# A change to a kernel

A Trainium2 kernel in Tile for eight cores. Each change is traced through the code before it is run; then its result is given, and at the end why.

## The inputs

From the reference program:

~~~python
D_MODEL = 1024
BATCH = 1
SEQ = 2048
DEPTH = 1
CHUNK = 64
D_MIX = D_MODEL
D_LRU = D_MIX // 2
D_ATTN = D_MIX - D_LRU
HEAD_DIM = 64
N_ATTN_HEADS = D_ATTN // HEAD_DIM
LRU_BLOCKS = 8
LRU_BLOCK_W = D_LRU // LRU_BLOCKS
CONV_W = 4
LRU_C = 8.0
Q_BLOCK = 128
N_IN = 2 * D_LRU + 4 * D_ATTN + N_ATTN_HEADS
DEEPNORM_ALPHA = (2.0 * DEPTH) ** 0.25
DEEPNORM_BETA = (8.0 * DEPTH) ** -0.25
LN_EPS = 1e-5
NEG_INF = -1e30
kernel_name = "hymba_rglru_fox_adaln_deepnorm"
_first_inputs = setup_float32
_narrow_inputs = setup_float32
~~~

The reference program's inputs, by name, type and shape, before any split over the cores:

~~~text
x: bfloat16 [1, 2048, 1024]
c: bfloat16 [1, 1024]
w_ada: bfloat16 [1, 1024, 3072]
b_ada: bfloat16 [1, 3072]
w_in: bfloat16 [1, 1024, 3080]
b_fgate: bfloat16 [1, 8]
conv_w: bfloat16 [1, 4, 512]
conv_b: bfloat16 [1, 512]
w_gate_a: bfloat16 [1, 8, 64, 64]
b_gate_a: bfloat16 [1, 512]
w_gate_x: bfloat16 [1, 8, 64, 64]
b_gate_x: bfloat16 [1, 512]
lru_lambda: bfloat16 [1, 512]
norm_lru: bfloat16 [1, 512]
norm_attn: bfloat16 [1, 512]
w_out: bfloat16 [1, 1024, 1024]
ln_gain: bfloat16 [1, 1024]
ln_bias: bfloat16 [1, 1024]
~~~

## The kernel

This version passes the check below.

~~~python
import contextlib
import math
from concourse import mybir, bass
from concourse.libnrt import PhysicalAddress, get_dma_mask_from_physical, logical_to_physical_core_id
AF = mybir.ActivationFunctionType
OP = mybir.AluOpType
AX = mybir.AxisListType
ET = mybir.EngineType
ALL = ("core_a", "core_b", "hbm")
NEG = -1e30
ALPHA = 2.0 ** 0.25
EPS = 1e-5
def input_shard_spec():
    return {
        "x": (None, ALL, None),
        "w_ada": (None, None, ALL),
        "b_ada": (None, ALL),
        "conv_w": (None, None, ALL),
        "conv_b": (None, ALL),
        "w_gate_a": (None, ALL, None, None),
        "b_gate_a": (None, ALL),
        "w_gate_x": (None, ALL, None, None),
        "b_gate_x": (None, ALL),
        "lru_lambda": (None, ALL),
        "norm_lru": (None, ALL),
        "norm_attn": (None, ALL),
    }
def kernel(tc, ins, outs):
    nc = tc.nc
    bf = mybir.dt.bfloat16
    f32 = mybir.dt.float32
    out = outs[0]
    G = [list(range(8))]
    V, S, P, T = nc.vector, nc.scalar, nc.gpsimd, nc.tensor
    with (
        tc.sbuf_pool(name="big", bufs=1) as big,
        tc.sbuf_pool(name="work", bufs=2) as work,
        tc.psum_pool(name="ps", bufs=2) as ps,
    ):
        every = [big.tile([128, 8, 8, 64], bf, name=f"every{j}") for j in range(4)]
        modall = big.tile([128, 8, 3], f32, name="modall")
        lfc = big.tile([128, 8, 2], f32, name="lfc")
        rml = big.tile([128, 8, 66], f32, name="rml")
        rma = [big.tile([64, 8, 128], bf, name=f"rma{t}") for t in range(2)]
        rsa = [big.tile([128, 8, 1], f32, name=f"rsa{t}") for t in range(2)]
        gath = [big.tile([128, 8, 1024], bf, name=f"gath{t}") for t in range(2)]
        def build(cc, order):
            s_ev, s_mod, s_lf, s_l, s_a, s_s, s_g = (
                cc.sems[0:4], cc.sems[4], cc.sems[5], cc.sems[6], cc.sems[7:9], cc.sems[9:11], cc.sems[11:19])
            def bcast(dst, src, sem, **kw):
                inc = cc.remote_dma_broadcast_einops(dst, src, remote_sem=sem, **kw)
                cc.wait_inc(sem, inc, acquire=[dst])
            S.preload_act_table_set("silu_and_others")
            cst = big.tile([8, 128], bf, name="cst")
            nc.sync.dma_start(out=cst[:], in_=ins["c"][0].rearrange("(k p) -> k p", k=8))
            xt = [big.tile([128, 1024], bf, name=f"xt{t}") for t in range(2)]
            nc.sync.dma_start(out=xt[0][:], in_=ins["x"][0, 0:128, :])
            wada = work.tile([128, 8, 384], bf, name="wada", tag="E", bufs=1)
            nc.sync.dma_start(out=wada[:], in_=ins["w_ada"][0].rearrange("(k p) n -> p k n", k=8))
            badas = big.tile([1, 384], bf, name="badas")
            nc.sync.dma_start(out=badas[:], in_=ins["b_ada"][:, :])
            nc.sync.dma_start(out=xt[1][:], in_=ins["x"][0, 128:256, :])
            pid = nc.sync.partition_id()
            wr = [big.tile([128, 8, 2, 64], bf, name=f"wr{m}") for m in range(3)]
            def load_w(m):
                for g in range(2):
                    src = ins["w_in"][0, :, bass.ds(pid * 64 + 512 * (2 * m + g), 64)]
                    nc.sync.dma_start(out=wr[m][:, :, g, :], in_=src.rearrange("(k p) f -> p k f", k=8))
            load_w(1)
            load_w(0)
            ident = big.tile([128, 128], bf, name="ident")
            P.memset(ident[:], 0.0)
            P.affine_select(out=ident[:], in_=ident[:], compare_op=OP.not_equal, fill=1.0, base=0,
                            pattern=[[-1, 128]], channel_multiplier=1)
            mhalf = big.tile([128, 8], f32, name="mhalf")
            P.memset(mhalf[:], -0.5)
            warm = big.tile([128, 512], bf, name="warm")
            V.memset(warm[:], 0.5)
            onesb = big.tile([128, 128], bf, name="onesb")
            V.memset(onesb[:], 1.0)
            onesf = big.tile([128, 128], f32, name="onesf")
            V.memset(onesf[:], 1.0)
            tiny = big.tile([128, 1], f32, name="tiny")
            V.memset(tiny[:], 1e-37)
            lnh = big.tile([128, 1], f32, name="lnh")
            V.memset(lnh[:], math.log(0.5))
            eps = big.tile([128, 1], f32, name="eps")
            V.memset(eps[:], EPS)
            zerob = big.tile([128, 128], bf, name="zerob")
            V.memset(zerob[:], 0.0)
            bones = big.tile([128, 2], bf, name="bones")
            V.memset(bones[:], 0.0)
            V.memset(bones[0:64, 0:1], 1.0)
            V.memset(bones[64:128, 1:2], 1.0)
            mones = big.tile([3, 128], bf, name="mones")
            V.memset(mones[:], -1.0)
            identf = big.tile([128, 128], f32, name="identf")
            P.tensor_copy(identf[:], ident[:])
            wf = big.tile([128, 8, 8], bf, name="wf")
            def keep_warm(n):
                pw = ps.tile([128, 2, 512], f32, name="pw", tag="w")
                for i in range(n):
                    T.matmul(pw[:, i % 2, :], onesb[:], warm[:], start=True, stop=True)
            cact = work.tile([8, 128], bf, name="cact")
            S.activation(cact[:], cst[:], AF.Silu)
            pc = ps.tile([128, 512], f32, name="pc", tag="pv")
            T.transpose(pc[:, 0:4].bitcast(bf), cact[:], ident[0:8, 0:8])
            cT = big.tile([128, 8], bf, name="cT")
            V.tensor_copy(cT[:], pc[:, 0:4].bitcast(bf))
            keep_warm(2)
            rs_, ag_ = [], []
            def ln_stats(t):
                st = work.tile([128, 2, 6], f32, name="st")
                for hh in range(2):
                    V.bn_stats(st[:, hh, :], xt[t][:, 512 * hh:512 * hh + 512])
                ag = work.tile([128, 2], f32, name="ag")
                V.bn_aggr(ag[:], st[:].rearrange("p a b -> p (a b)"))
                ve = work.tile([128, 1], f32, name="ve")
                V.tensor_scalar(ve[:], ag[:, 1:2], EPS, None, OP.add)
                rs = work.tile([128, 1], f32, name="rs")
                P.tensor_tensor(rs[:], ve[:], mhalf[:, 0:1], OP.pow)
                rs_.append(rs)
                ag_.append(ag)
            mine = [big.tile([128, 2, 8, 64], bf, name=f"mine{t}") for t in range(2)]
            def ln_apply(t):
                return ln_flip(ln_norm(t))
            def ln_norm(t):
                xh = work.tile([128, 1024], bf, name="xh", tag="xh", bufs=3)
                V.tensor_scalar(xh[:], xt[t][:], ag_[t][:, 0:1], rs_[t][:], OP.subtract, OP.mult)
                return xh
            def ln_flip(xh):
                pTs = []
                for kh in range(2):
                    pT = ps.tile([128, 2, 512], f32, name="pT", tag="w")[:, 0, :]
                    pTb = pT[:, 0:256].bitcast(bf).rearrange("p (k t) -> p k t", k=4)
                    for k in range(4):
                        kt = 4 * kh + k
                        T.transpose(pTb[:, k, :], xh[:, 128 * kt:128 * kt + 128], ident[:])
                    pTs.append(pTb.rearrange("p k (j t) -> p j k t", j=2))
                return pTs
            def ln_evac(t, pTs):
                V.tensor_copy(mine[t][:, :, 0:4, :], pTs[0])
                S.copy(mine[t][:, :, 4:8, :], pTs[1])
            def gather(t):
                for j in range(2):
                    bcast(every[2 * t + j][:], mine[t][:, j], s_ev[2 * t + j], repeat="R p k t -> S p R k t")
            ln_stats(0)
            pT0 = ln_apply(0)
            pm = ps.tile([128, 512], f32, name="pm", tag="pv")
            for i in range(3):
                for k in range(8):
                    T.matmul(pm[:, i:i + 1], wada[:, k, 128 * i:128 * i + 128], cT[:, k:k + 1],
                             start=(k == 0), stop=False)
                T.matmul(pm[:, i:i + 1], badas[:, 128 * i:128 * i + 128], onesb[0:1, 0:1],
                         start=False, stop=True)
            modc = big.tile([128, 3], f32, name="modc")
            V.tensor_copy(modc[:], pm[:, 0:3])
            keep_warm(8)
            bcast(modall[:], modc[:], s_mod, repeat="R p f -> S p R f")
            mod = modall[:].rearrange("p r i -> p (r i)")
            ln_evac(0, pT0)
            gather(0)
            P.memset(wf[:, 0, 0:1], 0.0)
            P.memset(wr[2][:, 0, 0, 0:1], 0.0)
            nc.sync.dma_start(out=wf[:], in_=ins["w_in"][0, :, 3072:3080].rearrange("(k p) f -> p k f", k=8))
            load_w(2)
            ln_stats(1)
            scl = big.tile([128, 8], f32, name="scl")
            V.tensor_scalar(scl[:], mod[:, 8:16], 1.0, None, OP.add)
            shb = big.tile([128, 8], bf, name="shb")
            V.tensor_copy(shb[:], mod[:, 0:8])
            wm = [big.tile([128, 8, 128], bf, name=f"wm{m}") for m in range(3)]
            bcol = big.tile([128, 3], f32, name="bcol")
            def modulate(m):
                for k in range(8):
                    V.tensor_scalar(wm[m][:, k, :], wr[m][:, k].rearrange("p g f -> p (g f)"), scl[:, k:k + 1], None,
                                    OP.mult)
            def wbias(m):
                pb = ps.tile([128, 512], f32, name="pb", tag="pv")
                for k in range(8):
                    T.matmul(pb[:, 0:1], wr[m][:, k].rearrange("p g f -> p (g f)"),
                             shb[:, k:k + 1], start=(k == 0), stop=(k == 7))
                V.tensor_copy(bcol[:, m:m + 1], pb[:, 0:1])
            qa = big.tile([128, 2048], bf, name="qa")
            ka = big.tile([128, 2048], bf, name="ka")
            xrB = big.tile([128, 1027], bf, name="xrB")
            sz = big.tile([128, 1024], bf, name="sz")
            vza = big.tile([128, 2048], bf, name="vza")
            def tok(ap, j):
                return ap.rearrange("p (r j t) -> p r j t", j=4, t=64)[:, :, j, :]
            def inproj_steps(j, m):
                pj = ps.tile([128, 512], f32, name="pj", **(dict(tag="s") if m < 2 else dict(tag="pv")))
                for k in range(8):
                    T.matmul(pj[:], wm[m][:, k, :], every[j][:, :, k, :], start=(k == 0), stop=(k == 7))
                    if k % 2 and k < 7:
                        yield
                pv3 = pj[:].rearrange("p (r t) -> p r t", r=8)
                if m == 0:
                    for h in range(2):
                        sl = slice(64 * h, 64 * h + 64)
                        V.tensor_scalar(tok(xrB[sl, 3:1027], j), pv3[0:64, 4 * h:4 * h + 4, :], bcol[0:64, 0:1], None,
                                        OP.add)
                    for h in range(2):
                        sl = slice(64 * h, 64 * h + 64)
                        S.activation(tok(sz[sl, :], j), pv3[64:128, 4 * h:4 * h + 4, :], AF.Silu,
                                     bias=bcol[64:128, 0:1])
                elif m == 1:
                    V.tensor_scalar(tok(qa[0:64, :], j), pv3[0:64], bcol[0:64, 1:2], 0.125, OP.add, OP.mult)
                    V.tensor_scalar(tok(ka[0:64, :], j), pv3[64:128], bcol[64:128, 1:2], None, OP.add)
                else:
                    S.activation(tok(vza[0:64, :], j), pv3[0:64], AF.Identity, bias=bcol[0:64, 2:3])
                    S.activation(tok(vza[64:128, :], j), pv3[64:128], AF.Silu, bias=bcol[64:128, 2:3])
            def inproj(j, m):
                for _ in inproj_steps(j, m):
                    pass
            modulate(1)
            wbias(1)
            xh1 = ln_norm(1)
            first = inproj_steps(0, 1)
            for _ in range(3):
                next(first)
            pT1 = ln_flip(xh1)
            ln_evac(1, pT1)
            next(first, None)
            gather(1)
            modulate(0)
            wbias(0)
            inproj(1, 1)
            triU = big.tile([128, 128], f32, name="triU")
            P.affine_select(out=triU[:], in_=onesf[:], compare_op=OP.is_ge, fill=0.0, base=0,
                            pattern=[[1, 128]], channel_multiplier=-1)
            maskqk = big.tile([128, 128], bf, name="maskqk")
            P.affine_select(out=maskqk[:], in_=zerob[:], compare_op=OP.is_ge, fill=NEG, base=0,
                            pattern=[[-1, 128]], channel_multiplier=1)
            maskkq = big.tile([128, 128], bf, name="maskkq")
            P.affine_select(out=maskkq[:], in_=zerob[:], compare_op=OP.is_ge, fill=NEG, base=0,
                            pattern=[[1, 128]], channel_multiplier=-1)
            wga = big.tile([128, 128], bf, name="wga")
            wgx = big.tile([128, 128], bf, name="wgx")
            P.memset(wga[:], 0.0)
            P.memset(wgx[:], 0.0)
            P.memset(qa[64:128, :], 0.0)
            P.memset(ka[64:128, :], 1.0)
            P.memset(xrB[0:64, 0:3], 0.0)
            bfg = big.tile([128, 8], bf, name="bfg")
            nc.sync.dma_start(out=bfg[:], in_=ins["b_fgate"][0].partition_broadcast(128))
            prow = big.tile([10, 2, 64], bf, name="prow")
            nc.sync.dma_start(out=prow[0:4, 0, :], in_=ins["conv_w"][0])
            for i, n in enumerate(["conv_b", "b_gate_a", "b_gate_x", "lru_lambda", "norm_lru", "norm_attn"]):
                nc.sync.dma_start(out=prow[4 + i:5 + i, 0, :], in_=ins[n][:, :])
            for h in range(2):
                sl = slice(64 * h, 64 * h + 64)
                nc.sync.dma_start(out=wga[sl, sl], in_=ins["w_gate_a"][0, 0])
                nc.sync.dma_start(out=wgx[sl, sl], in_=ins["w_gate_x"][0, 0])
            nc.sync.dma_start(out=qa[64:67, :], in_=mones[:].unsqueeze(1).to_broadcast([3, 16, 128]))
            P.tensor_copy(prow[:, 1, :], prow[:, 0, :])
            wfm = big.tile([128, 8, 8], bf, name="wfm")
            V.tensor_tensor(wfm[:], wf[:], scl[:].unsqueeze(2).to_broadcast([128, 8, 8]), OP.mult)
            inproj(0, 0)
            lfo = big.tile([128, 8, 2], f32, name="lfo")
            pf = ps.tile([128, 512], f32, name="pf", tag="pv")
            for k in range(8):
                T.matmul(pf[:, 16:24], shb[:, k:k + 1].to_broadcast([128, 128]), wf[:, k, :],
                         start=(k == 0), stop=(k == 7), skip_group_check=True)
            for t in range(2):
                for j in range(2):
                    for k in range(8):
                        T.matmul(pf[64 * j:64 * j + 64, 8 * t:8 * t + 8], mine[t][:, j, k, :], wfm[:, k, :],
                                 start=(k == 0), stop=(k == 7), skip_group_check=True)
            fz = work.tile([128, 2, 8], f32, name="fz")
            bff = work.tile([128, 8], f32, name="bff")
            V.tensor_tensor(bff[:], pf[:, 16:24], bfg[:], OP.add)
            V.tensor_tensor(fz[:], pf[:, 0:16].rearrange("p (t h) -> p t h", t=2),
                            bff[:].unsqueeze(1).to_broadcast([128, 2, 8]), OP.add)
            fab = work.tile([128, 2, 8], f32, name="fab")
            V.scalar_tensor_tensor(fab[:], fz[:], -1.0, fz[:], OP.mult, OP.max)
            S.preload_act_table_set("natural_log_exp_and_others")
            S.activation(fab[:], fab[:], AF.Exp, scale=-1.0)
            S.activation(fab[:], fab[:], AF.Ln, bias=1.0)
            V.scalar_tensor_tensor(lfo[:].rearrange("p h t -> p t h"), fz[:], 0.0, fab[:], OP.min, OP.subtract)
            bcast(lfc[:], lfo[:], s_lf, rearrange="R p S t -> S p R t")
            inproj(2, 1)
            pp = ps.tile([128, 512], f32, name="pp", tag="pv")
            T.transpose(pp[:, 0:5].bitcast(bf), prow[:].rearrange("r h c -> r (h c)"), ident[0:10, 0:10])
            pcol = big.tile([128, 10], f32, name="pcol")
            V.tensor_copy(pcol[:], pp[:, 0:5].bitcast(bf))
            cw, cb, lam = pcol[:, 0:4], pcol[:, 4:5], pcol[:, 7:8]
            sp = big.tile([128, 8], f32, name="sp")
            V.scalar_tensor_tensor(sp[:, 0:1], lam, -1.0, lam, OP.mult, OP.max)
            V.tensor_scalar(sp[:, 3:4], lam, -1.0, 0.0, OP.mult, OP.max)
            S.activation(sp[:, 1:2], sp[:, 0:1], AF.Exp, scale=-1.0)
            S.activation(sp[:, 2:3], sp[:, 1:2], AF.Ln, bias=1.0)
            S.preload_act_table_set("silu_and_others")
            inproj(1, 0)
            V.tensor_tensor(sp[:, 4:5], sp[:, 3:4], sp[:, 2:3], OP.add)
            sp4 = big.tile([128, 4], f32, name="sp4")
            V.tensor_scalar(sp4[:, 0:1], sp[:, 4:5], 4.0, None, OP.mult)
            V.tensor_scalar(sp4[:, 1:2], sp[:, 4:5], -4.0, None, OP.mult)
            V.tensor_scalar(sp4[:, 2:3], sp[:, 4:5], -8.0, None, OP.mult)
            hb = big.tile([128, 2], f32, name="hb")
            V.tensor_scalar(hb[:], pcol[:, 5:7], 0.5, None, OP.mult)
            dg = big.tile([128, 4, 128], bf, name="dg")
            for k in range(4):
                V.tensor_scalar(dg[:, k, :], ident[:], cw[:, k:k + 1], None, OP.mult)
            lf2 = lfc[:].rearrange("p r t -> p (r t)")
            cs = work.tile([128, 16], f32, name="cs")
            V.tensor_tensor_scan(cs[:], onesf[:, 0:16], lf2, 0.0, OP.mult, OP.add)
            cx = work.tile([128, 16], f32, name="cx")
            V.tensor_tensor(cx[:], cs[:], lf2, OP.subtract)
            inproj(3, 1)
            pd = ps.tile([128, 512], f32, name="pd", tag="pv")
            T.matmul(pd[:, 0:16], triU[:], lf2, start=True, stop=False)
            T.matmul(pd[:, 0:16], onesf[:], cx[:], start=False, stop=True)
            dd = work.tile([128, 16], f32, name="dd")
            V.tensor_copy(dd[:], pd[:, 0:16])
            d3 = work.tile([128, 3, 16], bf, name="d3")
            V.tensor_copy(d3[:, 0, :], dd[:])
            V.tensor_tensor(dd[:], dd[:], d3[:, 0, :], OP.subtract)
            V.tensor_copy(d3[:, 1, :], dd[:])
            V.tensor_tensor(dd[:], dd[:], d3[:, 1, :], OP.subtract)
            V.tensor_copy(d3[:, 2, :], dd[:])
            inproj(2, 0)
            modulate(2)
            wbias(2)
            pdt = ps.tile([128, 512], f32, name="pdt", tag="pv")
            pdb = pdt[0:48, 0:64].bitcast(bf)
            T.transpose(pdb, d3[:].rearrange("p s c -> p (s c)"), ident[:])
            drow = work.tile([48, 128], bf, name="drow")
            V.tensor_copy(drow[:], pdb)
            for s in range(3):
                nc.sync.dma_start(out=ka[64 + s:65 + s, :], in_=drow[16 * s:16 * s + 16, :])
                nc.sync.dma_start(out=qa[67 + s:68 + s, :], in_=drow[16 * s:16 * s + 16, :])
            inproj(3, 0)
            V.tensor_copy(xrB[64:128, 0:3], xrB[0:64, 1024:1027])
            va = big.tile([128, 16, 128], bf, name="va")
            P.memset(va[:, :, 0:64], 1.0)
            xa = [big.tile([128, 1024], f32, name=f"xa{t}") for t in range(2)]
            for t in range(2):
                P.tensor_scalar(xa[t][:], xt[t][:], ALPHA, None, OP.mult)
            wo = big.tile([128, 8, 1024], bf, name="wo")
            wov = ins["w_out"][0].rearrange("(k p) n -> p k n", k=8)
            nc.sync.dma_start(out=wo[:, 0:4], in_=wov[:, 0:4])
            nc.sync.dma_start(out=wo[:, 4:8], in_=wov[:, 4:8])
            gainb = big.tile([128, 1024], bf, name="gainb")
            biasb = big.tile([128, 1024], bf, name="biasb")
            nc.sync.dma_start(out=gainb[:], in_=ins["ln_gain"][0].partition_broadcast(128))
            nc.sync.dma_start(out=biasb[:], in_=ins["ln_bias"][0].partition_broadcast(128))
            pgt = ps.tile([128, 2, 512], f32, name="pgt", tag="w")
            for k in range(8):
                T.matmul(pgt[:, k // 4, 128 * (k % 4):128 * (k % 4) + 128],
                         mod[:, 16 + k:17 + k].to_broadcast([128, 128]), identf[:], start=True, stop=True)
            gateb = work.tile([128, 1024], bf, name="gateb", bufs=1)
            S.copy(gateb[:], pgt[:].rearrange("p a b -> p (a b)"))
            xc = big.tile([128, 1024], bf, name="xc")
            pcv = ps.tile([128, 2, 512], f32, name="pcv", tag="w")
            for n in range(2):
                for k in range(4):
                    T.matmul(pcv[:, n, :], dg[:, k, :], xrB[:, 512 * n + k:512 * n + k + 512],
                             start=(k == 0), stop=(k == 3))
            S.activation(xc[:], pcv[:].rearrange("p a b -> p (a b)"), AF.Identity, bias=cb)
            msl = big.tile([128, 8, 66], f32, name="msl")
            mslb = msl[:].bitcast(bf)
            msa = [big.tile([128, 8, 128], bf, name=f"msa{t}") for t in range(2)]
            qsa = [big.tile([128, 8, 1], f32, name=f"qsa{t}") for t in range(2)]
            ysq = work.tile([128, 2048], bf, name="ysq", tag="E", bufs=1)
            def sel(ap, t, g, lo):
                return ap.rearrange("p (s t i) -> p s t i", t=2, i=128)[:, 4 * g + lo:4 * g + 4, t, :]
            def rowmax(t, g):
                nm = work.tile([128, 4], bf, name="nm")
                for i in range(4):
                    qt = 8 * g + 2 * i + t
                    nk = 128 * (qt + 1)
                    nch = (nk + 511) // 512
                    nmt = work.tile([128, 4], f32, name="nmt")
                    for ch in range(nch):
                        w = min(512, nk - 512 * ch)
                        sp_ = ps.tile([128, 512], f32, name="s1", tag="s")
                        last = ch == nch - 1
                        T.matmul(sp_[:, 0:w], qa[:, 128 * qt:128 * qt + 128], ka[:, 512 * ch:512 * ch + w],
                                 start=True, stop=not last)
                        if last:
                            T.matmul(sp_[:, w - 128:w], ident[:], maskqk[:], start=False, stop=True)
                        V.tensor_reduce(nmt[:, ch:ch + 1], sp_[:, 0:w], axis=AX.X, op=OP.max, negate=True)
                        if last:
                            V.tensor_reduce(nm[:, i:i + 1], nmt[:, 0:nch], axis=AX.X, op=OP.min)
                        yield
                pmr = ps.tile([128, 512], f32, name="pmr", tag="s")
                for i in range(4):
                    T.matmul(pmr[96:97, 128 * i:128 * i + 128], nm[:, i:i + 1], ident[:], start=True, stop=True)
                S.copy(sel(qa[96:97, :], t, g, 0), pmr[96:97, :].rearrange("p (s i) -> p s i", s=4))
            def key_pairs(t, g):
                kmax = 8 * g + 6 + t
                kt = 0
                while kt <= kmax:
                    lo = max(0, (kt - t - 8 * g + 1) // 2)
                    pair = [kt]
                    if kt + 1 <= kmax and max(0, (kt + 2 - t - 8 * g) // 2) == lo:
                        pair.append(kt + 1)
                    yield t, g, pair, lo, kmax
                    kt += len(pair)
            def scores(t, g, pair, lo, kmax):
                n = 128 * (4 - lo)
                st2 = ps.tile([128, 2, 512], f32, name="st2", tag="w")
                for a, k in enumerate(pair):
                    diag = k >= 8 * g + t and (k - t) % 2 == 0
                    T.matmul(st2[:, a, 0:n], ka[:, 128 * k:128 * k + 128], sel(qa[:], t, g, lo),
                             start=True, stop=not diag)
                    if diag:
                        T.matmul(st2[:, a, 0:128], ident[:], maskkq[:], start=False, stop=True)
                pt = work.tile([128, 2, 512], bf, name="pt", bufs=4)
                S.activation(pt[:, 0:len(pair), 0:n], st2[:, 0:len(pair), 0:n], AF.Exp)
                return pt
            pvas = {}
            def values(t, g, pair, lo, kmax, pt):
                n = 128 * (4 - lo)
                if pair[0] == 0:
                    pvas[t, g] = ps.tile([128, 512], f32, name="pva", tag="pv")
                pva = pvas[t, g]
                for a, k in enumerate(pair):
                    T.matmul(pva[:, 512 - n:512], va[:, k, :], pt[:, a, 0:n], start=(k == 0), stop=(k == kmax),
                             skip_group_check=True)
                return pair[-1] == kmax
            def epilogue(t, g):
                pva = pvas[t, g]
                final = (t, g) == (1, 1)
                rc = work.tile([128, 512], f32, name="rc", bufs=1)
                S.activation(rc[64:128, :], pva[0:64, :], AF.Ln)
                S.activation(rc[64:128, :], rc[64:128, :], AF.Exp, scale=-1.0)
                ya = work.tile([128, 512], bf, name="ya")
                V.tensor_tensor(ya[64:128, :], pva[64:128, :], rc[64:128, :], OP.mult)
                yv = ya[64:128, :].rearrange("p (s i) -> p s i", s=4)
                if final:
                    S.activation(sel(ysq[64:128, :], t, g, 0), yv, AF.Square)
                else:
                    V.tensor_tensor(sel(ysq[64:128, :], t, g, 0), yv, yv, OP.mult)
                V.tensor_tensor(msa[t][64:128, 4 * g:4 * g + 4, :], yv, sel(vza[64:128, :], t, g, 0), OP.mult)
            def steps(f, n):
                for _ in range(n):
                    next(f, None)
            def rest(f):
                for _ in f:
                    pass
            def sumsq(dst, lo, ts, tag="s"):
                pss = ps.tile([128, 512], f32, name="pss", tag=tag)
                for c, t in enumerate(ts):
                    for s in range(8):
                        T.matmul(pss[:, 8 * c + s:8 * c + s + 1],
                                 ysq[lo:lo + 64, 256 * s + 128 * t:256 * s + 128 * t + 128],
                                 onesb[lo:lo + 64, 0:1], start=True, stop=True)
                V.tensor_copy(dst, pss[:, 0:8 * len(ts)].rearrange("p (c s) -> p s c", s=8))
            def exchange_lru():
                sumsq(msl[:, :, 64:66], 0, (0, 1))
                bcast(rml[:], msl[:], s_l, rearrange="R p S f -> S p R f")
            def exchange(t):
                bcast(rma[t][:], msa[t][64:128], s_a[t], rearrange="R p S f -> S p R f")
                sumsq(qsa[t][:], 64, (t,), "s" if t == 0 else "pv")
                bcast(rsa[t][:], qsa[t][:], s_s[t], rearrange="R p S f -> S p R f")
            def gating():
                for k in range(8):
                    P.tensor_tensor(wo[:, k, :], wo[:, k, :], gateb[:], OP.mult)
                    yield
            def pairs(dst, src):
                sv = src.rearrange("p (a h) f -> p a h f", h=2)
                for h in range(2):
                    V.tensor_copy(dst[64 * h:64 * h + 64], sv[:, :, h, :])
            def early(t):
                yl = work.tile([128, 4, 128], bf, name="yl", bufs=1)
                pairs(yl, rml[64 * t:64 * t + 64].bitcast(bf)[:, :, 0:128])
                r1 = work.tile([128, 1], f32, name="r1")
                V.tensor_reduce(r1[:], rml[:, :, 64 + t:65 + t].rearrange("p r c -> p c r"), axis=AX.X, op=OP.add)
                S.activation(r1[:], r1[:], AF.Ln, scale=1.0 / 512, bias=eps[:])
                S.activation(r1[:], r1[:], AF.Exp, scale=-0.5)
                yield
                for n in range(2):
                    sl = slice(512 * n, 512 * n + 512)
                    pq = ps.tile([128, 512], f32, name="pq", tag="s")
                    for k in range(4):
                        T.matmul(pq[:], yl[:, k, :], wo[:, k, sl], start=(k == 0), stop=(k == 3))
                    V.scalar_tensor_tensor(xa[t][:, sl], pq[:], r1[:], xa[t][:, sl], OP.mult, OP.add)
                    yield
            def late(t, yo):
                yp = work.tile([128, 4, 128], bf, name="yp", bufs=1)
                pairs(yp, rma[t][:])
                ss = work.tile([128, 2], f32, name="ss")
                V.tensor_reduce(ss[:, 0:1], rsa[t][:].rearrange("p r c -> p c r"), axis=AX.X, op=OP.add)
                gg = work.tile([128, 2], f32, name="gg")
                S.activation(gg[:, 0:1], ss[:, 0:1], AF.Ln, scale=1.0 / 512, bias=eps[:])
                S.activation(gg[:, 0:1], gg[:, 0:1], AF.Exp, scale=0.5)
                V.tensor_scalar(ss[:, 1:2], ss[:, 0:1], EPS / 512, EPS * EPS, OP.mult, OP.add)
                po = [ps.tile([128, 512], f32, name=f"po{n}", tag="s") for n in range(2)]
                for n in range(2):
                    T.matmul(po[n][:], onesb[:], warm[:], start=True, stop=True)
                yield
                S.activation(po[0][:], xa[t][:, 0:512], AF.Identity, scale=gg[:, 0:1])
                V.tensor_scalar(po[1][:], xa[t][:, 512:1024], gg[:, 0:1], None, OP.mult)
                yield
                st = work.tile([128, 2, 6], f32, name="st3")
                for n in range(2):
                    sl = slice(512 * n, 512 * n + 512)
                    for k in range(4):
                        T.matmul(po[n][:], yp[:, k, :], wo[:, 4 + k, sl], start=False, stop=(k == 3),
                                 skip_group_check=True)
                    V.bn_stats(st[:, n, :], po[n][:])
                    yield
                ag = work.tile([128, 2], f32, name="ag3")
                V.bn_aggr(ag[:], st[:].rearrange("p a b -> p (a b)"))
                rs = work.tile([128, 1], f32, name="rs3")
                S.activation(rs[:], ag[:, 1:2], AF.Ln, bias=ss[:, 1:2])
                S.activation(rs[:], rs[:], AF.Exp, scale=-0.5)
                nmr = work.tile([128, 1], f32, name="nmr")
                V.scalar_tensor_tensor(nmr[:], ag[:, 0:1], -1.0, rs[:], OP.mult, OP.mult)
                xn = work.tile([128, 1024], bf, name="xn", tag="xh", bufs=3)
                S.activation(xn[:, 0:512], po[0][:], AF.Identity, scale=rs[:], bias=nmr[:])
                V.tensor_scalar(xn[:, 512:1024], po[1][:], ag[:, 0:1], rs[:], OP.subtract, OP.mult)
                for q in range(4):
                    sl = slice(256 * q, 256 * q + 256)
                    V.tensor_tensor(xn[:, sl], xn[:, sl], gainb[:, sl], OP.mult)
                    V.tensor_tensor(yo[:, sl], xn[:, sl], biasb[:, sl], OP.add)
            def collect(t, yo, cols, sems):
                for arm in tc.SwitchCoreId([ET.Pool, ET.SP], n=128):
                    lr = arm.logical % 8
                    base = arm.logical - lr
                    ph = [logical_to_physical_core_id(base + r, arm.node_id_4, trn_type="TRN2") for r in range(8)]
                    masks = [get_dma_mask_from_physical(p, ph[0]) for p in ph]
                    pa = PhysicalAddress.from_phys(ph[0])
                    ov = out[0].rearrange("(r t p) d -> t p r d", t=2, p=128)[t]
                    for c, sem in zip(cols, sems):
                        cc.remote_dma(gath[t][:, lr, c], yo[:, c], remote_sem=sem, pid=pa.pnc, routing_id=pa.rid,
                                      dma_engine_mask=masks[lr])
                        if lr == 0:
                            cc.wait_inc(sem, sum(bin(m).count("1") for m in masks), acquire=[gath[t][:, :, c]])
                            nc.sync.dma_start(out=ov[:, :, c], in_=gath[t][:, :, c])
            order.close()
            order.enter_context(tc.manual_schedule(engines={ET.PE, ET.Activation, ET.Pool, ET.SP}))
            rm00, rm01, rm10, rm11 = rowmax(0, 0), rowmax(0, 1), rowmax(1, 0), rowmax(1, 1)
            for _ in inproj_steps(0, 2):
                steps(rm00, 1)
            steps(rm00, 1)
            tg = []
            for gi, wg in enumerate((wga, wgx)):
                pg = ps.tile([128, 2, 512], f32, name="pg", tag="w")
                for n in range(2):
                    T.matmul(pg[:, n, :], wg[:], xc[:, 512 * n:512 * n + 512], start=True, stop=True)
                if gi == 0:
                    tt = work.tile([128, 1024], f32, name="tr", tag="L", bufs=3)
                else:
                    tt = work.tile([128, 1024], bf, name="ti", tag="xh", bufs=3)
                S.activation(tt[:], pg[:].rearrange("p a b -> p (a b)"), AF.Tanh, bias=hb[:, gi:gi + 1], scale=0.5)
                tg.append(tt)
                steps(rm00, 1)
            th = big.tile([128, 1024], bf, name="th")
            for _ in inproj_steps(1, 2):
                steps(rm01, 1)
            rest(rm00)
            S.activation(th[:], tg[0][:], AF.Tanh, scale=sp4[:, 0:1], bias=sp4[:, 0:1])
            for _ in inproj_steps(2, 2):
                steps(rm01, 1)
            steps(rm01, 2)
            for _ in inproj_steps(3, 2):
                steps(rm01, 1)
            steps(rm01, 1)
            S.preload_act_table_set("natural_log_exp_and_others")
            a2 = big.tile([128, 1024], bf, name="a2")
            la = work.tile([128, 1024], f32, name="la", tag="L", bufs=3)
            lm = work.tile([128, 1024], f32, name="lm", tag="L", bufs=3)
            hs = big.tile([128, 1024], bf, name="hs")
            hini = work.tile([128, 1], f32, name="hini")
            def vtrans():
                for hv in range(2):
                    pvt = ps.tile([128, 512], f32, name="pvt", tag="pv")
                    pvb = pvt[:].bitcast(bf)[:, 0:512].rearrange("p (c f) -> p c f", c=8)
                    for c in range(8):
                        T.transpose(pvb[:, c, :], vza[0:64, 1024 * hv + 128 * c:1024 * hv + 128 * c + 128],
                                    ident[0:64, 0:64])
                    V.tensor_copy(va[:, 8 * hv:8 * hv + 8, 64:128], pvb)
                V.tensor_scalar(vza[64:128, :], vza[64:128, :], pcol[64:128, 9:10], None, OP.mult)
            def lru():
                S.activation(a2[:], tg[0][:], AF.Exp, scale=sp4[:, 2:3], bias=sp4[:, 2:3])
                P.tensor_tensor(tg[1][:], tg[1][:], xc[:], OP.mult)
                P.tensor_tensor(tg[1][:], tg[1][:], xc[:], OP.add)
                V.tensor_scalar(a2[:], a2[:], 1.0, None, OP.add)
                V.tensor_tensor(a2[:], a2[:], th[:], OP.mult)
                yield
                S.activation(la[:], tg[0][:], AF.Exp, scale=sp4[:, 1:2], bias=sp4[:, 1:2])
                V.tensor_scalar(sz[:], sz[:], pcol[:, 8:9], None, OP.mult)
                yield
                S.activation(lm[:], a2[:], AF.Ln, bias=tiny[:])
                yield
                S.activation(a2[:], lm[:], AF.Exp, scale=0.5, bias=lnh[:])
                V.tensor_tensor(a2[:], a2[:], tg[1][:], OP.mult)
                yield
                V.tensor_tensor_scan(hs[0:64, :], la[0:64, :], a2[0:64, :], 0.0, OP.mult, OP.add)
                V.tensor_copy(hini[64:128, :], hs[0:64, 1023:1024])
                P.tensor_tensor(ysq[0:64, 0:1024], hs[0:64, :], hs[0:64, :], OP.mult)
                yield
                V.tensor_tensor_scan(hs[64:128, :], la[64:128, :], a2[64:128, :], hini[64:128, :], OP.mult, OP.add)
                P.tensor_tensor(ysq[0:64, 1024:2048], hs[64:128, :], hs[64:128, :], OP.mult)
                yield
                for h in range(2):
                    sl = slice(64 * h, 64 * h + 64)
                    for t in range(2):
                        hv = hs[sl, :].rearrange("p (s t i) -> p s t i", t=2, i=128)[:, :, t, :]
                        zv = sz[sl, :].rearrange("p (s t i) -> p s t i", t=2, i=128)[:, :, t, :]
                        V.tensor_tensor(mslb[64 * t:64 * t + 64, 4 * h:4 * h + 4, 0:128], hv, zv, OP.mult)
                    yield
            L = lru()
            yo = [work.tile([128, 1024], bf, name=f"yo{t}", bufs=1) for t in range(2)]
            C = gating()
            E0, E1, L0, L1 = early(0), early(1), late(0, yo[0]), late(1, yo[1])
            stream = [p for tg_ in ((0, 0), (0, 1), (1, 0), (1, 1)) for p in key_pairs(*tg_)]
            fill = {
                0: [(rm01, 2)], 1: [(L, 1), (rm01, 20), (rm10, 1)], 2: [(rm10, 2)], 3: [(L, 1), (rm10, 2)],
                4: [(rm10, 1), (C, 3)], 5: [(L, 1), (rm10, 20), (rm11, 1)], 6: [(L, 1), (rm11, 2)],
                7: [(rm11, 2), (C, 1)],
                8: [(rm11, 2), (C, 1)], 9: [(rm11, 2), (C, 1)], 10: [(rm11, 2), (C, 1)], 11: [(rm11, 2), (C, 1)],
                12: [(rm11, 20), (L, 1)], 13: [(L, 1)], 14: [(L, 1)], 15: [(L, 1)],
                17: [(E0, 1)], 19: [(E0, 1)], 20: [(E0, 1), (E1, 1)], 21: [(E1, 1)], 22: [(E1, 1), (L0, 1)], 23: [(L0, 1)],
            }
            queue = []
            def drain_one():
                p, pt = queue.pop(0)
                if values(*p, pt):
                    epilogue(p[0], p[1])
            for i, p in enumerate(stream):
                queue.append((p, scores(*p)))
                if i == 1:
                    vtrans()
                if len(queue) > 2:
                    drain_one()
                if i == 16:
                    exchange_lru()
                    exchange(0)
                for f, n in fill.get(i, []):
                    steps(f, n)
            quarters = [slice(256 * c, 256 * c + 256) for c in range(4)]
            drain_one()
            drain_one()
            steps(L0, 2)
            exchange(1)
            rest(L0)
            collect(0, yo[0], quarters, s_g[0:4])
            keep_warm(9)
            rest(L1)
            collect(1, yo[1], quarters, s_g[4:8])
        shared = [e[:] for e in every] + [modall[:], lfc[:]] + [rml[:]] + [r[:] for r in rma + rsa] + [g[:] for g in gath]
        with tc.collective(replica_groups=G, shared_outs=shared, sems=19) as cc:
            with contextlib.ExitStack() as order:
                order.enter_context(tc.manual_schedule(engines={ET.PE, ET.Activation, ET.DVE, ET.Pool, ET.SP}))
                build(cc, order)
~~~

## The check

Each version is built for the chip and then run in the instruction-level simulator with its race detector on. The run must end, and the outputs must be finite and agree with the reference within bounds. A version can fail by a data race, a semaphore race, a deadlock, NaN or inf, wrong values, a read of memory that it has not written, or a refusal by the build. The simulator fills memory that was never written with NaN and refuses most reads of bytes that still belong to an earlier tile. Tile gives a tile its slot at its first write; tiles of one tag take their slots in the order in which the code first writes them, while other ready work may be reordered; a deadlock over slots is found when the kernel is built.

## Change 1, to the kernel above

~~~diff
--- before.py
+++ after.py
@@ -169,6 +169,8 @@
             V.tensor_scalar(scl[:], mod[:, 8:16], 1.0, None, OP.add)
             shb = big.tile([128, 8], bf, name="shb")
             V.tensor_copy(shb[:], mod[:, 0:8])
+            gtb = big.tile([128, 8], bf, name="gtb")
+            V.tensor_copy(gtb[:], mod[:, 16:24])
             wm = [big.tile([128, 8, 128], bf, name=f"wm{m}") for m in range(3)]
             bcol = big.tile([128, 3], f32, name="bcol")
             def modulate(m):
@@ -188,8 +190,8 @@
             vza = big.tile([128, 2048], bf, name="vza")
             def tok(ap, j):
                 return ap.rearrange("p (r j t) -> p r j t", j=4, t=64)[:, :, j, :]
-            def inproj_steps(j, m):
-                pj = ps.tile([128, 512], f32, name="pj", **(dict(tag="s") if m < 2 else dict(tag="pv")))
+            def inproj_steps(j, m, tag=None):
+                pj = ps.tile([128, 512], f32, name="pj", tag=tag or ("s" if m < 2 else "pv"))
                 for k in range(8):
                     T.matmul(pj[:], wm[m][:, k, :], every[j][:, :, k, :], start=(k == 0), stop=(k == 7))
                     if k % 2 and k < 7:
@@ -210,11 +212,18 @@
                 else:
                     S.activation(tok(vza[0:64, :], j), pv3[0:64], AF.Identity, bias=bcol[0:64, 2:3])
                     S.activation(tok(vza[64:128, :], j), pv3[64:128], AF.Silu, bias=bcol[64:128, 2:3])
-            def inproj(j, m):
-                for _ in inproj_steps(j, m):
+            def inproj(j, m, tag=None):
+                for _ in inproj_steps(j, m, tag):
                     pass
             modulate(1)
             wbias(1)
+            gateb = big.tile([128, 1024], bf, name="gateb")
+            for n in range(2):
+                pgt = ps.tile([128, 512], f32, name="pgt", tag="s")
+                for k in range(4):
+                    T.matmul(pgt[:, 128 * k:128 * k + 128],
+                             gtb[:, 4 * n + k:4 * n + k + 1].to_broadcast([128, 128]), ident[:], start=True, stop=True)
+                S.copy(gateb[:, 512 * n:512 * n + 512], pgt[:])
             xh1 = ln_norm(1)
             first = inproj_steps(0, 1)
             for _ in range(3):
@@ -291,6 +300,23 @@
             S.activation(sp[:, 1:2], sp[:, 0:1], AF.Exp, scale=-1.0)
             S.activation(sp[:, 2:3], sp[:, 1:2], AF.Ln, bias=1.0)
             S.preload_act_table_set("silu_and_others")
+            inproj(3, 1)
+            lf2 = lfc[:].rearrange("p r t -> p (r t)")
+            cs = work.tile([128, 16], f32, name="cs")
+            V.tensor_tensor_scan(cs[:], onesf[:, 0:16], lf2, 0.0, OP.mult, OP.add)
+            cx = work.tile([128, 16], f32, name="cx")
+            V.tensor_tensor(cx[:], cs[:], lf2, OP.subtract)
+            pd = ps.tile([128, 512], f32, name="pd", tag="pv")
+            T.matmul(pd[:, 0:16], triU[:], lf2, start=True, stop=False)
+            T.matmul(pd[:, 0:16], onesf[:], cx[:], start=False, stop=True)
+            dd = work.tile([128, 16], f32, name="dd")
+            V.tensor_copy(dd[:], pd[:, 0:16])
+            d3 = work.tile([128, 3, 16], bf, name="d3")
+            V.tensor_copy(d3[:, 0, :], dd[:])
+            V.tensor_tensor(dd[:], dd[:], d3[:, 0, :], OP.subtract)
+            V.tensor_copy(d3[:, 1, :], dd[:])
+            V.tensor_tensor(dd[:], dd[:], d3[:, 1, :], OP.subtract)
+            V.tensor_copy(d3[:, 2, :], dd[:])
             inproj(1, 0)
             V.tensor_tensor(sp[:, 4:5], sp[:, 3:4], sp[:, 2:3], OP.add)
             sp4 = big.tile([128, 4], f32, name="sp4")
@@ -302,26 +328,6 @@
             dg = big.tile([128, 4, 128], bf, name="dg")
             for k in range(4):
                 V.tensor_scalar(dg[:, k, :], ident[:], cw[:, k:k + 1], None, OP.mult)
-            lf2 = lfc[:].rearrange("p r t -> p (r t)")
-            cs = work.tile([128, 16], f32, name="cs")
-            V.tensor_tensor_scan(cs[:], onesf[:, 0:16], lf2, 0.0, OP.mult, OP.add)
-            cx = work.tile([128, 16], f32, name="cx")
-            V.tensor_tensor(cx[:], cs[:], lf2, OP.subtract)
-            inproj(3, 1)
-            pd = ps.tile([128, 512], f32, name="pd", tag="pv")
-            T.matmul(pd[:, 0:16], triU[:], lf2, start=True, stop=False)
-            T.matmul(pd[:, 0:16], onesf[:], cx[:], start=False, stop=True)
-            dd = work.tile([128, 16], f32, name="dd")
-            V.tensor_copy(dd[:], pd[:, 0:16])
-            d3 = work.tile([128, 3, 16], bf, name="d3")
-            V.tensor_copy(d3[:, 0, :], dd[:])
-            V.tensor_tensor(dd[:], dd[:], d3[:, 0, :], OP.subtract)
-            V.tensor_copy(d3[:, 1, :], dd[:])
-            V.tensor_tensor(dd[:], dd[:], d3[:, 1, :], OP.subtract)
-            V.tensor_copy(d3[:, 2, :], dd[:])
-            inproj(2, 0)
-            modulate(2)
-            wbias(2)
             pdt = ps.tile([128, 512], f32, name="pdt", tag="pv")
             pdb = pdt[0:48, 0:64].bitcast(bf)
             T.transpose(pdb, d3[:].rearrange("p s c -> p (s c)"), ident[:])
@@ -329,9 +335,10 @@
             V.tensor_copy(drow[:], pdb)
             for s in range(3):
                 nc.sync.dma_start(out=ka[64 + s:65 + s, :], in_=drow[16 * s:16 * s + 16, :])
-                nc.sync.dma_start(out=qa[67 + s:68 + s, :], in_=drow[16 * s:16 * s + 16, :])
-            inproj(3, 0)
-            V.tensor_copy(xrB[64:128, 0:3], xrB[0:64, 1024:1027])
+                nc.scalar.dma_start(out=qa[67 + s:68 + s, :], in_=drow[16 * s:16 * s + 16, :])
+            modulate(2)
+            wbias(2)
+            inproj(2, 0, "pv")
             va = big.tile([128, 16, 128], bf, name="va")
             P.memset(va[:, :, 0:64], 1.0)
             xa = [big.tile([128, 1024], f32, name=f"xa{t}") for t in range(2)]
@@ -345,19 +352,6 @@
             biasb = big.tile([128, 1024], bf, name="biasb")
             nc.sync.dma_start(out=gainb[:], in_=ins["ln_gain"][0].partition_broadcast(128))
             nc.sync.dma_start(out=biasb[:], in_=ins["ln_bias"][0].partition_broadcast(128))
-            pgt = ps.tile([128, 2, 512], f32, name="pgt", tag="w")
-            for k in range(8):
-                T.matmul(pgt[:, k // 4, 128 * (k % 4):128 * (k % 4) + 128],
-                         mod[:, 16 + k:17 + k].to_broadcast([128, 128]), identf[:], start=True, stop=True)
-            gateb = work.tile([128, 1024], bf, name="gateb", bufs=1)
-            S.copy(gateb[:], pgt[:].rearrange("p a b -> p (a b)"))
-            xc = big.tile([128, 1024], bf, name="xc")
-            pcv = ps.tile([128, 2, 512], f32, name="pcv", tag="w")
-            for n in range(2):
-                for k in range(4):
-                    T.matmul(pcv[:, n, :], dg[:, k, :], xrB[:, 512 * n + k:512 * n + k + 512],
-                             start=(k == 0), stop=(k == 3))
-            S.activation(xc[:], pcv[:].rearrange("p a b -> p (a b)"), AF.Identity, bias=cb)
             msl = big.tile([128, 8, 66], f32, name="msl")
             mslb = msl[:].bitcast(bf)
             msa = [big.tile([128, 8, 128], bf, name=f"msa{t}") for t in range(2)]
@@ -533,9 +527,22 @@
             order.close()
             order.enter_context(tc.manual_schedule(engines={ET.PE, ET.Activation, ET.Pool, ET.SP}))
             rm00, rm01, rm10, rm11 = rowmax(0, 0), rowmax(0, 1), rowmax(1, 0), rowmax(1, 1)
+            tiles = (x for r in (rm00, rm01, rm10, rm11) for x in r)
+            for _ in inproj_steps(3, 0, "pv"):
+                steps(tiles, 1)
+            V.tensor_copy(xrB[64:128, 0:3], xrB[0:64, 1024:1027])
+            steps(tiles, 1)
+            xc = big.tile([128, 1024], bf, name="xc")
+            pcv = ps.tile([128, 2, 512], f32, name="pcv", tag="w")
+            for n in range(2):
+                for k in range(4):
+                    T.matmul(pcv[:, n, :], dg[:, k, :], xrB[:, 512 * n + k:512 * n + k + 512],
+                             start=(k == 0), stop=(k == 3))
+                steps(tiles, 1)
+            S.activation(xc[:], pcv[:].rearrange("p a b -> p (a b)"), AF.Identity, bias=cb)
             for _ in inproj_steps(0, 2):
-                steps(rm00, 1)
-            steps(rm00, 1)
+                steps(tiles, 1)
+            steps(tiles, 1)
             tg = []
             for gi, wg in enumerate((wga, wgx)):
                 pg = ps.tile([128, 2, 512], f32, name="pg", tag="w")
@@ -547,18 +554,15 @@
                     tt = work.tile([128, 1024], bf, name="ti", tag="xh", bufs=3)
                 S.activation(tt[:], pg[:].rearrange("p a b -> p (a b)"), AF.Tanh, bias=hb[:, gi:gi + 1], scale=0.5)
                 tg.append(tt)
-                steps(rm00, 1)
+                steps(tiles, 1)
             th = big.tile([128, 1024], bf, name="th")
             for _ in inproj_steps(1, 2):
-                steps(rm01, 1)
-            rest(rm00)
+                steps(tiles, 1)
             S.activation(th[:], tg[0][:], AF.Tanh, scale=sp4[:, 0:1], bias=sp4[:, 0:1])
-            for _ in inproj_steps(2, 2):
-                steps(rm01, 1)
-            steps(rm01, 2)
-            for _ in inproj_steps(3, 2):
-                steps(rm01, 1)
-            steps(rm01, 1)
+            for j in (2, 3):
+                for _ in inproj_steps(j, 2):
+                    steps(tiles, 1)
+                steps(tiles, 1)
             S.preload_act_table_set("natural_log_exp_and_others")
             a2 = big.tile([128, 1024], bf, name="a2")
             la = work.tile([128, 1024], f32, name="la", tag="L", bufs=3)
@@ -609,12 +613,12 @@
             E0, E1, L0, L1 = early(0), early(1), late(0, yo[0]), late(1, yo[1])
             stream = [p for tg_ in ((0, 0), (0, 1), (1, 0), (1, 1)) for p in key_pairs(*tg_)]
             fill = {
-                0: [(rm01, 2)], 1: [(L, 1), (rm01, 20), (rm10, 1)], 2: [(rm10, 2)], 3: [(L, 1), (rm10, 2)],
-                4: [(rm10, 1), (C, 3)], 5: [(L, 1), (rm10, 20), (rm11, 1)], 6: [(L, 1), (rm11, 2)],
-                7: [(rm11, 2), (C, 1)],
-                8: [(rm11, 2), (C, 1)], 9: [(rm11, 2), (C, 1)], 10: [(rm11, 2), (C, 1)], 11: [(rm11, 2), (C, 1)],
-                12: [(rm11, 20), (L, 1)], 13: [(L, 1)], 14: [(L, 1)], 15: [(L, 1)],
-                17: [(E0, 1)], 19: [(E0, 1)], 20: [(E0, 1), (E1, 1)], 21: [(E1, 1)], 22: [(E1, 1), (L0, 1)], 23: [(L0, 1)],
+                0: [(tiles, 2)], 1: [(L, 1), (tiles, 2)], 2: [(L, 1), (tiles, 2)], 3: [(L, 1), (tiles, 2)],
+                4: [(tiles, 2), (C, 3)], 5: [(L, 1), (tiles, 2)], 6: [(tiles, 2)],
+                7: [(tiles, 2), (C, 1)], 8: [(tiles, 2), (C, 1)], 9: [(tiles, 20), (L, 1), (C, 1)], 10: [(L, 1), (C, 1)],
+                11: [(L, 1), (C, 1)], 12: [(L, 1)],
+                15: [(E0, 1)], 16: [(E0, 1)], 17: [(E0, 1), (E1, 1)], 18: [(E1, 1)],
+                19: [(E1, 1), (L0, 1)], 20: [(L0, 1)], 21: [(L0, 1)], 22: [(L0, 1)], 23: [(L0, 1)],
             }
             queue = []
             def drain_one():
@@ -627,17 +631,18 @@
                     vtrans()
                 if len(queue) > 2:
                     drain_one()
+                if i == 13:
+                    exchange_lru()
                 if i == 16:
-                    exchange_lru()
                     exchange(0)
                 for f, n in fill.get(i, []):
                     steps(f, n)
             quarters = [slice(256 * c, 256 * c + 256) for c in range(4)]
             drain_one()
             drain_one()
-            steps(L0, 2)
+            rest(L0)
+            keep_warm(5)
             exchange(1)
-            rest(L0)
             collect(0, yo[0], quarters, s_g[0:4])
             keep_warm(9)
             rest(L1)
~~~

### Trace

1. The diff, in order.
- `gtb` (bf16 [128,8]) is copied from `mod[:, 16:24]`.
- `inproj_steps` and `inproj` gain a `tag` argument.
- `gateb` is built early in `big`, from two one-bank `pgt` tiles of tag "s". The late `gateb` in `work`, with its two-bank "w" tile, goes.
- `inproj(3, 1)` and the `lf2`/`cs`/`cx`/`pd`/`d3` chain move ahead of `inproj(1, 0)`.
- The `qa[67+s]` loads move to `nc.scalar`. `modulate(2)` and `wbias(2)` move after them, and `inproj(2, 0, "pv")` follows.
- `inproj(3, 0, "pv")`, the `xrB` carry copy and the convolution move into the second schedule, mixed with one generator `tiles` over all four rowmaxes.
- `fill` is renumbered. `exchange_lru` moves to i == 13, and L0 is finished before `exchange(1)`.

2. Gate values. `modc` has three columns per core, gathered as `"p (r i)"`, so columns 16 to 23 are the gate blocks for k = 0..7. Tile n = 0 uses `gtb` columns 0..3, and n = 1 uses 4..7. `S.copy(gateb[:, 512 * n:...])` puts block k at 128k, as the old copy did. Rounding happens before a multiplication by `ident` (ones and zeros), whereas before it happened on the write to bf16 `gateb`. Each sum has one nonzero term, so the bf16 result is the same. Both operands are bf16, and the zero-step stationary form matches `shb[:, k:k + 1].to_broadcast`.

3. Does `start=True` four times in one bank spoil earlier columns? The Trainium skill's PSUM page says that the first-matmul flag clears status bits over the bank but not the data. No block accumulates, so the 512 columns survive until the copy.

4. Slots of "s" here. `pgt` n = 0 and n = 1 take the two slots, and `pj` of `inproj_steps(0, 1)` takes the first after its `S.copy`. ACT's copies stand before the `ln_evac(1)` copy and need only these matmuls, so PE is not caught in a cycle. `gtb` is written before its read, and `ident` was written by Pool earlier. Space: `gateb` moves 2 KiB from one pool to the other, and `gtb` adds 32 bytes. `identf` now has no reader, which leaves no bad read.

5. The moved decay chain. `lf2` reads `lfc`, whose `bcast` stands after `lfo`, earlier in the code. `inproj(3, 1)` needs `every[3]` from `gather(1)` and `wm[1]`, both issued earlier. DVE order is now `inproj(3, 1)` evacuation, scan, `cx`, `dd`, `d3`, then `inproj(1, 0)` evacuation. PE runs `inproj(3, 1)`, `pd`, `inproj(1, 0)`, `pdt`. Could DVE stalled on `lfc` hold up a peer's send? Each core's `lfo` is earlier on its own DVE, so no cross-core cycle forms. `triU`, `onesf` and `cx` are written before `pd`.

6. Scalar-queue DMAs. `qa[67 + s:68 + s, :]` is plain bf16 to bf16, legal on ACT's hardware DGE. ACT waits for `drow`, which needs `pdt` on PE and a DVE copy. The ACT work PE needs before `pdt` (the Silu reads that free `pj`) stands earlier on ACT. Rows 67..69 were zeroed by `P.memset(qa[64:128, :], 0.0)`; Tile orders that overlap. The first rowmax matmul reads all of `qa`, so it waits for these loads.

7. `inproj(2, 0, "pv")` follows `pdt` and `pb`. Each is read by a DVE copy, so a "pv" slot frees. `inproj_steps(3, 0, "pv")` yields at k = 1, 3, 5 and holds one "pv" slot while rowmax uses "s". Rowmax takes no "pv" slot, so no slot cycle arises.

8. Carry and convolution. Tokens 1021..1023 of the first half come from j = 3, h = 0. Is `xrB[0:64, 1024:1027]` copied after that write? The `for` loop runs the generator to its end, evacuation included, before the `V.tensor_copy` line, so the dependency holds with DVE unlisted. `pcv` reads follow it, `xc` follows `pcv`, and the `pg` matmuls follow `xc`.

9. Counting `tiles`. Chunks for (0,0): 1+1+2+2 = 6; (0,1): 3+3+4+4 = 14; (1,0): 6; (1,1): 14. Total 40. A rowmax's `pmr` and row-96 copy run on the step after its last chunk. Steps before the stream: 3+1 for `inproj_steps(3, 0)`, 2 in the convolution (6), 3+1 (10), 2 gates (12), 3 (15), 4 and 4 (23).
- rm00 closes at step 7, before i = 0.
- rm01 closes at step 21, before the stream.
- rm10 closes at step 27, reached at i = 1.
- rm11 closes at step 41, reached at i = 8, since i = 0..8 give 18 steps.

10. Stream length. `key_pairs` gives (0,0): [0],[1,2],[3,4],[5,6] = 4; (0,1): four pairs, [8], three pairs = 8; (1,0): 4; (1,1): 8. So indices are 0-3, 4-11, 12-15, 16-23. Row 96 of (1,0) is ready by i = 1 and first needed at i = 12; (1,1) is ready by i = 8 and needed at i = 16. Each group's own columns of row 96 are still zero while its rowmax reads them.

11. `lru` has 8 yields: L steps stand at i = 1, 2, 3, 5, 9, 10, 11, 12, eight in all. So `mslb` and the lower half of `ysq` are issued before `exchange_lru` at i = 13. Gating: 3 at i = 4 and one each at 7 to 11 make 8, before E0's first `wo` matmul at i = 16.

12. `exchange(0)` at i = 16. Item i-2 is drained at trip i, so the last pair of (0,1), item 11, reaches `epilogue(0, 1)` at i = 13. `msa[0]` and the upper `ysq` for t = 0 are complete.

13. "s" after rowmax. `pss` at 13 is copied out, and E0 at 15 does only r1. `pss` at 16 comes before E0's `pq` at 16 and 17. E1's `pq` tiles come at 18 and 19, the latter before L0's first step in `[(E1, 1), (L0, 1)]`. L0 then holds both slots: 19 warm matmuls, 20 seeds, 21 and 22 accumulation, 23 normalisation. No other "s" tile appears until `rest(L1)`, since `exchange(1)` uses "pv". `yl` (bufs=1): E1's first write at 17 follows E0's last matmul.

14. Does L0's seed still accumulate? The warm matmuls set the status bits across both banks, ACT and DVE writes leave them alone, and score matmuls work in "w" banks. So `start=False` adds to the seed.

15. Does L0 on PE during the stream block on peers that block on this core? `yp` waits for `rma[0]` from `exchange(0)` at i = 16. That send depends only on i ≤ 13 attention work and, for its sums, matmuls ahead of L0. All cores send before they need the data, and `exchange(1)` comes later everywhere. The lines do not print which queue takes `wait_inc`, but the order of exchanges is kept and each semaphore has one exchange.

16. Tables. `inproj(3, 0)`'s Silu, Tanh and Identity precede the `natural_log_exp_and_others` preload. `rest(L0)` before the tail is empty, and `keep_warm(5)` writes "w" only. `xn` on "xh" finds `xh` and `ti` long released.

17. Forecast: no fault follows from the traced lines. The riskiest access is L0's two-slot hold of "s" inside the stream; it closes with E1's last step at i = 19 standing first in the list, and rm11 ending at i = 8. The version is expected to pass; the remaining doubt is an unseen scheduling cycle.

Verdict before the run: it passes the check (chance of passing: 87 in 100).

### Result

The version passed the check.

## Why change 1 passed

A near version read memory that it had not written, or went out of bounds:

~~~text
concourse.bass_interp.WorkerFailure: Worker process crashed during simulation: 1 (exit code 1), 2 (exit code 1), 3 (exit code 1), 4 (exit code 1), 5 (exit code 1), 6 (exit code 1), 7 (exit code 1), 8 (exit code 1)
Worker 1 raised ValueError: drow_544: access pattern [[2048, 3], [1, 2048]] at element offset 0, with 2-byte elements, spans bytes [0, 4096) of each partition, counted from the tensor's first byte there, but the tensor's bytes there are [0, 256). On trn2 a run past the end does not wrap into the next partition: it lands on whatever is allocated after the tensor in the same one. Keep the access inside the tensor, or allocate one tensor that covers the whole range
[cut]
~~~

From that version to this one:

~~~diff
--- before.py
+++ after.py
@@ -334,7 +334,7 @@
             drow = work.tile([48, 128], bf, name="drow")
             V.tensor_copy(drow[:], pdb)
-            d48 = drow[:].rearrange("(s c) p -> s c p", s=3)
-            nc.sync.dma_start(out=ka[64:67, :].rearrange("s (c p) -> s c p", c=16), in_=d48)
-            nc.sync.dma_start(out=qa[67:70, :].rearrange("s (c p) -> s c p", c=16), in_=d48)
+            for s in range(3):
+                nc.sync.dma_start(out=ka[64 + s:65 + s, :], in_=drow[16 * s:16 * s + 16, :])
+                nc.scalar.dma_start(out=qa[67 + s:68 + s, :], in_=drow[16 * s:16 * s + 16, :])
             modulate(2)
             wbias(2)
~~~

The place that broke in the near version is the move of the decay rows from `drow` (48 partitions of 128 bf16 values) into single rows of `ka` and `qa`.

The near version viewed it as `drow[:].rearrange("(s c) p -> s c p", s=3)`. Its pattern, `[[2048, 3], [1, 2048]]`, starts three partitions 16 rows apart (16 × 128 = 2048) and then runs 2048 elements inside one partition. That is 4096 bytes, where `drow` owns 256. The message refuses it, and does not say whether the `ka` or the `qa` DMA raised it; both use `d48`.

The message says that a run past the end does not wrap into the next partition. The Trainium skill's DMA page gives the rule: on the SBUF side the partition comes from dim 0 alone, and later steps run inside the row.

Here `in_=drow[16 * s:16 * s + 16, :]` keeps the 16 partitions in dim 0 and 128 elements inside each row, and the destination `qa[67 + s:68 + s, :]` is one row of 16 × 128 = 2048 elements. The loop stands in the kernel before the change too; the change only moves the `qa` copies to `nc.scalar`.

The renumbered schedule also holds: `tiles` needs 41 steps, gets 23 before the stream and 18 by i = 8, while L0 first takes "s" at i = 19, behind the last E1 step.

The trace in hindsight. The forecast was right. Steps 9 to 13 decided it: the recounts give 40 chunks, 24 stream items, 8 `lru` yields and 8 gating steps.

Step 13 is false in "E0 at 15 does only r1": that step first fills `yl` through `pairs(...)`. It takes no "s" tile, so the slot count stands.

Step 15 is false in "which queue takes `wait_inc`": by default none does; it executes nothing and holds back later accesses to the acquired buffers.

Step 6 is false in "reads all of `qa`": the first rowmax matmul reads only the 128 columns `qa[:, 128 * qt:128 * qt + 128]`, on all partitions. The loads write those columns of rows 67 to 69 too, so it still waits for them.

Step 6 also tested dtype and order for the `drow` DMAs but not their partition pattern, the point that broke the near version. Step 17's doubt about an unseen scheduling cycle is settled for the build and the simulator. The chip is not run.

To carry over. When a change rewrites or re-queues DMAs that spread SBUF partitions into one row, check that the SBUF-side pattern steps partitions only in dim 0 and stays within the tensor's bytes per partition.
